# A change to a kernel

A Trainium2 kernel in Tile. Each change is traced through the code before it is run; then its result is given, and at the end why.

## The inputs

From the reference program:

~~~python
D_MODEL = 1024
BATCH = 1
SEQ = 256
DEPTH = 2
GRID_W = 64
CTX_LEN = 256
HEAD_DIM = 64
A_Q_HEADS = 16
A_KV_HEADS = 4
A_GROUP = A_Q_HEADS // A_KV_HEADS
WINDOW = 128
BLOCK = 128
B_HEADS = D_MODEL // (2 * HEAD_DIM)
N_EXPERTS = 16
N_GROUPS = 4
GROUP_SIZE = N_EXPERTS // N_GROUPS
TOP_K = 2
GROUP_SCORE_K = 2
D_EXPERT = D_MODEL // 2
ROPE_THETA = 10000.0
N_A_LAYERS = (DEPTH + 1) // 2
N_B_LAYERS = DEPTH // 2
DEEPNORM_ALPHA = (2 * DEPTH) ** 0.25
DEEPNORM_BETA = (8 * DEPTH) ** -0.25
LN_EPS = 1e-6
SUBLN_EPS = 1e-5
NEG_INF = -1e30
ATTN_SCALE = HEAD_DIM ** -0.5
kernel_name = "hybrid_swa_diffattn_sharedrouter_moe_dit"
F32 = jnp.float32
_drawn_inputs = setup_inputs
def setup_inputs(seed: int = 0) -> dict:
    key = jax.random.key(seed)
    ks = jax.random.split(key, 22)
    def nrm(k, shape, scale):
        return jax.random.normal(k, shape, F32) * scale
    D = D_MODEL
    qa = A_Q_HEADS * HEAD_DIM
    kva = A_KV_HEADS * HEAD_DIM
    dq = B_HEADS * 2 * HEAD_DIM
    return {
        "x": nrm(ks[0], (BATCH, SEQ, D), 1.0),
        "c": nrm(ks[1], (BATCH, D), 1.0),
        "ctx": nrm(ks[2], (BATCH, CTX_LEN, D), 1.0),
        "c_ctx": nrm(ks[3], (D,), 1.0),
        "w_ada": nrm(ks[4], (DEPTH, D, 6 * D), 0.5 * D ** -0.5),
        "b_ada": nrm(ks[5], (DEPTH, 6 * D), 0.02),
        "wqkv_a": nrm(ks[6], (N_A_LAYERS, D, qa + 2 * kva), D ** -0.5),
        "wo_a": nrm(ks[7], (N_A_LAYERS, qa, D), qa ** -0.5 * DEEPNORM_BETA),
        "sink_a": nrm(ks[8], (N_A_LAYERS, A_Q_HEADS), 0.5),
        "wqkv_b": nrm(ks[9], (N_B_LAYERS, D, 3 * dq), D ** -0.5),
        "wo_b": nrm(ks[10], (N_B_LAYERS, dq, D), dq ** -0.5 * DEEPNORM_BETA),
        "lambda_b": nrm(ks[11], (N_B_LAYERS, 4, HEAD_DIM), 0.1),
        "subln_b": 1.0 + nrm(ks[12], (N_B_LAYERS, 2 * HEAD_DIM), 0.02),
        "ln_attn_g": 1.0 + nrm(ks[13], (DEPTH, D), 0.02),
        "ln_attn_b": nrm(ks[14], (DEPTH, D), 0.02),
        "ln_ffn_g": 1.0 + nrm(ks[15], (DEPTH, D), 0.02),
        "ln_ffn_b": nrm(ks[16], (DEPTH, D), 0.02),
        "w_router": nrm(ks[17], (D, N_EXPERTS), D ** -0.5),
        "router_bias": nrm(ks[18], (N_EXPERTS,), 0.01),
        "w_gate": nrm(ks[19], (DEPTH, N_EXPERTS, D, D_EXPERT), D ** -0.5),
        "w_up": nrm(ks[20], (DEPTH, N_EXPERTS, D, D_EXPERT), D ** -0.5),
        "w_down": nrm(ks[21], (DEPTH, N_EXPERTS, D_EXPERT, D), D_EXPERT ** -0.5 * DEEPNORM_BETA),
    }
def setup_inputs(seed=0):
    import zlib
    import numpy as np
    out = dict(_drawn_inputs(seed))
    spreads = {}
    factors = {'b_ada': 3.048,
     'sink_a': 43.319,
     'lambda_b': 5.329,
     'subln_b': 113.424,
     'router_bias': 2.817}
    for name, (base, spread) in spreads.items():
        noise = np.random.default_rng([zlib.crc32(name.encode()), seed]).standard_normal(out[name].shape)
        drawn = base * np.exp(spread * noise) if base else spread * noise
        out[name] = __import__('jax').numpy.asarray(drawn.astype(out[name].dtype))
    for name, factor in factors.items():
        out[name] = (out[name] * factor).astype(out[name].dtype)
    return out
~~~

## The kernel

This version passes the check below. Parts that the changes do not touch are left out, as marked.

~~~python
import math
from contextlib import ExitStack
import concourse.bass as bass
import concourse.tile as tile
from concourse import mybir
from concourse.bass import ds
from concourse._compat import with_exitstack
FT = mybir.dt.float32
FR = mybir.dt.float32r
BF = mybir.dt.bfloat16
I32 = mybir.dt.int32
AF = mybir.ActivationFunctionType
OP = mybir.AluOpType
AX = mybir.AxisListType
D = 1024
NT = 4
# ... lines 17 to 32 left out
C_LOW = 1212
C_QM2 = 1340
# ... lines 35 to 39 left out
NCON = 1438
NPAR = 561
FIXED = (0, 1, 2), (7, 11, 15)
CAPS = (3, 2, 2, 5, 4, 3, 3, 3, 3, 2, 2, 2, 2, 2, 2, 2), (1, 1, 2, 5, 4, 3, 2, 1, 1, 1, 1, 1, 1, 1, 1, 1)
MOST = 16, 12
@with_exitstack
def backbone(ctx: ExitStack, tc: tile.TileContext, xin, cv, consts, params, w_ada, lnrows, wqkv_a, wo_a,
# ... lines 47 to 53 stand in the diff
    psum = ctx.enter_context(tc.tile_pool(name="psum", bufs=2, space=bass.MemoryType.PSUM))
    small = ctx.enter_context(tc.tile_pool(name="small", bufs=4))
    BANKS = {"b": 6, "tp": 2}
    def bank(tag="b"):
        return psum.tile([128, 512], FT, tag=tag, name=tag, bufs=BANKS[tag])
    def after(i, first, reason, wait=True):
        kind = mybir.DependencyClass.Sync if wait else mybir.DependencyClass.NoSync
        tc.add_manual_dep(i.ins, first.ins.name, mybir.DependencyInfo(kind, mybir.DependencyReason.DATA), reason=reason)
    def warm(n):
        if n:
            ps = bank()
            for _ in range(n):
                nc.tensor.matmul(ps[:, :128], ident, ident, start=True, stop=True)
    def show(name, ap):
        if dbg is not None and name in dbg:
            nc.gpsimd.dma_start(dbg[name], ap)
# ... lines 70 to 84 stand in the diff
    state = {"next": 0, "routed": False, "stop": 999, "behind": None}
    used, loads = {}, []
    pools = [[ring, RING, len(stream), None]]
    lent, lists = {}, {}
    def pump(most=99):
        while state["next"] < min(len(stream), state["stop"]) and most > 0:
            for p in pools:
                if p[1] and state["next"] < p[2]:
# ... lines 93 to 97 left out
            key = stream[state["next"]]
# ... lines 99 to 139 left out
    def widen(name, n, last, start=True):
# ... lines 141 to 148 left out
    con = keep.tile([128, NCON], FT, name="con")
    hpools, opools = [tc.tile_pool(name="hpool0", bufs=1)], [tc.tile_pool(name="opool0", bufs=1)]
    H0, O0 = hpools[0].__enter__(), opools[0].__enter__()
    cvr = O0.tile([16, 128], FT, name="cvr", bufs=1)
    X = keep.tile([128, NT, D], FT, name="X")
# ... lines 154 to 166 left out
    colt = par[:, 0:129]
# ... lines 168 to 172 left out
    ident = con[:, C_ID:C_ID + 128]
    ones = con[:, C_ONE:C_ONE + 128]
    tri = con[:, C_TRI:C_TRI + 128]
    mhalf = keep.tile([128, 1], FT, name="mhalf")
    nc.vector.memset(mhalf, -0.5)
    x2D = [tc.dram_tile([512 * 2 // (l + 1), 512], FT, name=f"x2_{l}") for l in range(2)]
# ... lines 179 to 185 stand in the diff
    pc = bank("tp")
    nc.tensor.transpose(pc[:, :16], sl, ident[:16, :16])
    for s in range(2):
        nc.vector.tensor_copy(cst[:, :, s], pc[:, 8 * s:8 * s + 8])
    lam = keep.tile([128, 8], FT, name="lam")
    lscr = O0.tile([128, 64], FT, name="lscr", bufs=1)
    nlam = lam[:, 5:6]
    subg = keep.tile([128, 1], FT, name="subg")
    nc.vector.tensor_scalar(subg, colt[:, 128:129], 1.0 - LAM_INIT, None, op0=OP.mult)
    def lambdas(behind):
        after(nc.vector.tensor_scalar(nsink, nsink, -1.0, None, op0=OP.mult), behind, "less urgent", False)
        for i in range(2):
            m = nc.vector.tensor_tensor(lscr, lamt[:, 128 * i:128 * i + 64], lamt[:, 128 * i + 64:128 * i + 128], op=OP.mult)
            after(m, behind, "less urgent", False)
            nc.vector.tensor_reduce(lam[:, i:i + 1], lscr, op=OP.add, axis=AX.X)
# ... lines 201 to 224 stand in the diff
        g = colt[:, 96 + 8 * l:104 + 8 * l]
        b = colt[:, 112 + 8 * l:120 + 8 * l]
        bt = small.tile([128, 2, 8], FT, name="bt", bufs=1)
# ... lines 228 to 238 stand in the diff
        eng.dma_start(t, src[None, :].to_broadcast([128, D]))
        return t
    def mod_bcast(H, l, z):
        return [row_bcast(H, l, v, z, f"h{i}") for i, v in enumerate((2, 4, 3))]
    def first_rows(H, l):
        return mod_bcast(H, l, 0) + [ln_bcast(H, l, 0, "h3")]
# ... lines 245 to 267 left out
    def project3(pool, ps, hi, lo, w, ts, k0=0, k1=8, between=None):
        steps, split, i = [], None, None
        for k in range(k0, k1):
# ... lines 271 to 283 left out
            steps = []
    def rope(pool, ps, dst, t, nh, both=None):
# ... lines 286 to 311 left out
    def attention_a(A, H, qT):
        kk = [A.tile([128, 4, 512], FR, name=f"kk{i}", bufs=1) for i in range(2)]
        va = A.tile([128, NT, 256], FT, name="va", bufs=1)
        idr = A.tile([128, 128], FR, name="idr", bufs=1)
        nc.scalar.activation(idr, ident, AF.Copy)
        todo = list(rest)
        def next_ada(n=1):
            for _ in range(n):
                if todo:
# ... lines 321 to 326 stand in the diff
            lo = [H.tile([128, 2, 512], FR, name=f"h{p}", bufs=1) for p in range(4)]
            sc = P.tile([128, 2, 8], FT, name="sc1", bufs=1)
            ts = list(range(NT))
            ps = [bank() for _ in ts]
            def scales(i):
                ada(A, 0, 2 + i)
                nc.vector.tensor_scalar(sc[:, :, 4 * i:4 * i + 4], modc[:, 0, :, 8 + 4 * i:12 + 4 * i], 1.0, None, op0=OP.add)
            def ready(k, split, _):
# ... lines 335 to 338 left out
            for i in range(2):
                ada(A, 0, i)
                project3(P, ps, hi, lo, weight("kva", i).rearrange("p (k n) -> p k n", k=4), ts, 4 * i, 4 * i + 4,
                         between=ready)
# ... lines 343 to 368 left out
            def between(s, k):
                if s == 0 and 0 < k < 5:
                    keys(k - 1)
                if k in (2, 4, 6):
                    next_ada()
            for s in range(2):
                ps = [bank() for _ in ts]
                project3(P, ps, hi, lo, weight("qkva", s).rearrange("p (k n) -> p k n", k=8), ts,
                         between=lambda k, *_: between(s, k))
# ... lines 378 to 384 left out
        with tc.tile_pool(name="core", bufs=1) as P:
            return heads_a(P, H, qT, kk, va, idr, next_ada, todo)
    def heads_a(P, H, qT, kk, va, idr, next_ada, todo):
# ... lines 388 to 405 left out
        class Unit:
# ... lines 407 to 436 left out
            def turn(self, kc):
                if kc >= self.nk // 128:
                    return
                pt = bank("tp")
                for g in range(4):
                    nc.tensor.transpose(pt[:, 128 * g:128 * g + 128], self.pr[g][:, 128 * kc:128 * kc + 128], ident)
                pT = P.tile([128, 512], FT, name="pT", bufs=8)
                if kc % 2:
                    nc.vector.tensor_copy(pT, pt)
                else:
                    nc.scalar.activation(pT, pt, AF.Copy)
                self.pT.append(pT)
# ... lines 449 to 472 left out
        for n, key in enumerate(order + [None]):
# ... lines 474 to 499 left out
    def attention_b(P, H, O, L, hi, lo, oT, ps):
        cm = tc.tile_pool(name="half0", bufs=1, side="right", reuse_waits="tile")
        top = tc.tile_pool(name="half1", bufs=1, reuse_waits="tile")
        G = P.tile([128, 2, D], FT, name="rows2", bufs=1)
        for i in range(2):
            nc.sync.dma_start(G[:, i], lnrows[0, 2 + i:3 + i, :].to_broadcast([128, D]))
        F = [cm.__enter__(), top.__enter__()]
# ... lines 507 to 515 left out
        later = []
        def between(s, k, i):
            if later and k >= (2 if s > 1 else 4):
                later.pop(0)(i)
            if s == 4 and k:
                update(k - 1, i)
            if s == 3 and k == 1:
                update(7, i)
            if s == 3 and k > 2 or s in (1, 5):
                heads.step(i)
            if s == 5 and k in (3, 5, 7):
                heads.step(i)
        def turn(i, s, t, q):
            pt = bank("tp")
            for j in range(4):
                tp = nc.tensor.transpose(pt[:, 128 * j:128 * j + 128], q[:, 128 * j:128 * j + 128], ident)
                after(tp, i, "less urgent", False)
            c = slice(128 * t, 128 * t + 128)
            for m in range(2):
                own, other = slice(64 * m, 64 * m + 64), slice(64 - 64 * m, 128 - 64 * m)
                src = pt[own].rearrange("p (j k) -> p j k", j=4)
                if s > 1:
                    x = kk[s % 2]
                    halves(src, x[own, :, m, c], x[other, :, m, c])
                    continue
                x = qh[s % 2]
                for r in (own, other):
                    nc.scalar.activation(x[r, :, m, c], src, AF.Copy, scale=SCALE)
                nc.vector.scalar_tensor_tensor(ql[s % 2][own, :, c], src, SCALE, x[own, :, m, c].bitcast(FT),
                                               op0=OP.mult, op1=OP.subtract)
        for s in SLICES:
            ts = list(range(NT if s > 1 else 2))
            if s != 2:
                ps = [bank() for _ in ts]
                project3(P, ps, hi, lo, weight("qkvb", s).rearrange("p (k n) -> p k n", k=8), ts,
                         between=lambda k, _, i, s=s: between(s, k, i))
# ... lines 552 to 567 left out
    def Heads(P, H, O, L, kk, qh, ql, vb, oT):
        state = {}
        class Unit:
# ... lines 571 to 581 left out
            def score(self, m, behind=None):
                ps = bank()
                f, j = self.f, self.h % 4
                own = slice(64 * m, 64 * m + 64)
# ... lines 586 to 602 left out
            def turn(self, behind=None):
                pt = bank("tp")
                for kc in range(4):
                    x = nc.tensor.transpose(pt[:, 128 * kc:128 * kc + 128], self.pr[:, 0, 128 * kc:128 * kc + 128], ident)
                    if behind:
                        after(x, behind, "less urgent", False)
                self.aT = P.tile([128, 512], FT, name="aT" if self.n < 8 else ("aT", "wh", "wl")[self.n % 3], bufs=2)
                nc.scalar.activation(self.aT, pt, AF.Copy)
# ... lines 611 to 621 left out
        def normed_heads(u, po):
# ... lines 623 to 634 left out
            def rest(behind=None):
                pt = bank("tp")
                for j in range(4):
                    x = nc.tensor.transpose(pt[:, 128 * j:128 * j + 128], od[:, j, :], ident)
                    if behind:
                        after(x, behind, "less urgent", False)
                nc.scalar.activation(oT[:, 4 * s:4 * s + 4, 128 * t:128 * t + 128],
                                     pt.rearrange("p (j k) -> p j k", j=4), AF.Copy, scale=subg)
            return rest
        keys = [(t, 4 * f + h) for f in range(2) for t in range(2) for h in range(4)]
        us, later = [], []
# ... lines 646 to 648 left out
        def steps():
# ... lines 650 to 665 left out
        walk = steps()
# ... lines 667 to 670 left out
        def rest():
            while "over" not in state:
                walk.send(None)
        def run(top):
            rows = first_rows(H, 1)
            for n in range(10, 16 + 3):
# ... lines 677 to 688 left out
                if n > 10:
                    r = us[n - 3].value()
                    if r:
                        later.append((n + 4, r))
            return rows, [r for _, r in later]
        Heads.step, Heads.rest, Heads.run = step, rest, run
        return Heads
    gates = [keep.tile([128, 2, NT], FT, name="gates")] * 2
    ixx = [keep.tile([128, 128], I32, name="ixx")] * 2
    ixy = [keep.tile([128, 128], I32, name="ixy")] * 2
    ixz = [keep.tile([128, 128], I32, name="ixz")] * 2
# ... lines 700 to 708 stand in the diff
        R = Router(P, l, nt)
        stats = {}
        def attended(t):
            z = t // 2
            if t == 2:
                rows[:3] = mod_bcast(H, l, 1)
            st = small.tile([128, 2, 6], FT, name="bst")
            placed = None
            for n in range(2):
                ps = bank()
                for k in range(8):
                    i = nc.tensor.matmul(ps, oT[:, k, 128 * t:128 * t + 128], w[n][:, k, :], start=k == 0, stop=k == 7)
                    if placed:
                        after(i, placed, "more urgent", False)
                        placed = None
                    if k == 1:
# ... lines 725 to 732 stand in the diff
                if n:
                    if t == 0:
                        R.sums()
                    R.turn(t, 0)
                elif t:
                    R.turn(t - 1, 1)
                    normalise(t - 1)
                tm = P.tile([128, 512], FT, name="tm", bufs=2)
                u = X[:, t, 512 * n:512 * n + 512]
                nc.vector.tensor_tensor(tm, ps, rows[0][:, 512 * n:512 * n + 512], op=OP.mult)
                i = nc.vector.scalar_tensor_tensor(u, u, ALPHA, tm, op0=OP.mult, op1=OP.add)
                nc.vector.bn_stats(st[:, n, :], u)
            if t == nt - 1:
# ... lines 746 to 752 stand in the diff
            stats[t] = r, nm, rows[1], rows[2]
            return R.scaled(t, r, nm)
        def normalise(t):
            r, nm, a2, b2 = stats.pop(t)
            x = X[:, t, :]
            h2 = P.tile([128, D], FT, name="h2", bufs=2)
            dst = x2D[l][256 * t:256 * t + 256, :].rearrange("(p s) d -> p s d", s=2)
            if t < nt - 1:
# ... lines 761 to 779 left out
            rows2(nc.gpsimd, slice(512, 768))
            rows2(nc.vector, slice(768, 1024), R.chose)
            nc.scalar.dma_start(dst[:, 1], h2[:, 512:])
        def last(behind):
            x = X[:, nt - 1, :]
            after(nc.vector.tensor_mul(x, x, g), behind, "less urgent", False)
            return nc.vector.tensor_add(x, x, b)
# ... lines 787 to 796 stand in the diff
            self.sel = P.tile([128, nt, 16], FT, name="r_sel", bufs=1)
            self.s = P.tile([128, nt, 16], FT, name="r_s", bufs=1)
            self.lists = bank()
            self.w = P.tile([128, nt // 2, 8, 32], FT, name="r_w", bufs=1)
            self.c = P.tile([128, nt // 2, 32], FT, name="r_c", bufs=1)
            self.off = {}
            self.pend = []
            self.turned = None
# ... lines 805 to 815 left out
        def sm(self, shape, name, dt=FT, bufs=1):
            return self.P.tile([128] + shape, dt, name="r_" + name, bufs=bufs)
# ... lines 818 to 828 left out
        def turn(self, t, n):
            z = t // 2
            hr = self.P.tile([128, 4, 128], FT, name="hr", bufs=2)
            pt = bank("tp")
            for j in range(4):
                self.turned = nc.tensor.transpose(pt[:, 128 * j:128 * j + 128],
                                                  X[:, t, 512 * n + 128 * j:512 * n + 128 * j + 128], ident)
            nc.scalar.activation(hr, pt.rearrange("p (j k) -> p j k", j=4), AF.Copy)
            def logits():
                if n == 0:
                    self.pl = bank()
                pl = self.pl
                for j in range(4):
                    self.logit = nc.tensor.matmul(pl[:, :16], hr[:, j, :], self.w[:, z, 4 * n + j, 0:16],
                                                  start=n == 0 and j == 0, stop=n == 1 and j == 3)
                if n:
                    r, o = self.off.pop(t)
                    nc.vector.scalar_tensor_tensor(self.s[:, t], pl[:, :16], r, o, op0=OP.mult, op1=OP.add)
                    nc.scalar.activation(self.s[:, t], self.s[:, t], AF.Sigmoid)
            self.pend.append(logits)
# ... lines 849 to 857 left out
        def choose(self, t):
            sm = self.sm
# ... lines 860 to 864 left out
            bm = sm([4, 4], "bm")
            nc.vector.scalar_tensor_tensor(bm, rk, 1.5, bg, op0=OP.is_lt, op1=OP.mult)
            gs = sm([1, 4], "gs")
            nc.vector.tensor_reduce(gs[:, 0], bm, op=OP.add, axis=AX.X)
            gr = self.ranks(gs, 1, "g")
            gsel = sm([4], "gsel")
            nc.vector.tensor_scalar(gsel, gr[:, 0], 0.5, None, op0=OP.is_lt)
            gb = gsel[:, :, None].to_broadcast([128, 4, 4])
# ... lines 873 to 884 stand in the diff
            after(i, self.logit if t == self.nt - 1 else self.turned, "more urgent", False)
# ... lines 886 to 891 stand in the diff
                after(i, behind, "less urgent", False)
            ai = sm([2], "ai", I32)
            with nc.allow_low_precision("whole numbers below 8192"):
                nc.vector.tensor_reduce(ai, aw, op=OP.add, axis=AX.X)
            rc = sm([2, 2], "rc", I32)
            nc.vector.tensor_scalar(rc[:, 0], ai, 6, None, op0=OP.arith_shift_right)
            nc.vector.tensor_scalar(rc[:, 1], ai, 63, None, op0=OP.bitwise_and)
            rcf = sm([2, 2], "rcf")
            nc.vector.tensor_copy(rcf, rc)
            for k in range(2):
                oh = sm([2, 128], "oh", bufs=2)
                nc.vector.tensor_scalar(oh[:, 0], con[:, C_I64:C_I64 + 128], rcf[:, 1, k:k + 1], None, op0=OP.is_equal)
                v = C_V + 2 * t + k
                self.lastop = nc.vector.tensor_scalar(oh[:, 1], con[:, C_I128:C_I128 + 128], rcf[:, 0, k:k + 1],
# ... lines 906 to 911 stand in the diff
            return placed
        def weights(self, t, selk):
            sm = self.sm
            sw = sm([2, 16], "sw")
            after(nc.vector.tensor_mul(sw, selk, self.s[:, None, t, :].to_broadcast([128, 2, 16])), self.lastop,
                  "more urgent", False)
            sk = sm([2], "sk")
            nc.vector.tensor_reduce(sk, sw, op=OP.add, axis=AX.X)
# ... lines 920 to 923 left out
        def finish(self, last):
            l, nt = self.l, self.nt
            pl = self.lists[:, :128]
            nx = 24
            wide = "p (e c) -> p e c"
            own = slice(7, None, 4) if l else slice(0, 3)
            pl = pl.rearrange(wide, c=8)[:, own, :]
            ax, ay, az = [lists["fix"][:, i] for i in range(3)]
            nc.vector.tensor_scalar(ay.rearrange(wide, c=8), pl, con[:, C_HM1:C_HM1 + 1], None, op0=OP.add)
            ix = nc.vector.tensor_scalar(ax, ay, 0xffff - 1024, None, op0=OP.bitwise_and)
# ... lines 934 to 956 stand in the diff
                return x[:, :, None].to_broadcast([128, 16, 16])
            iota = con[:, C_I128:C_I128 + 128]
            key, b, q = sm([16], "key"), sm([16, 16], "before"), sm([16], "place")
            i = nc.vector.tensor_add(key, cnt, con[:, C_PREF:C_PREF + 16])
            after(i, behind, "less urgent", False)
            nc.vector.memset(key[:, own], -16.0)
            nc.vector.tensor_tensor(b, each(key), of(key), op=OP.is_gt)
            nc.vector.tensor_reduce(q, b, op=OP.add, axis=AX.X)
# ... lines 965 to 967 left out
            units = sm([16], "units")
            nc.vector.tensor_copy(units[:, 0:3], v[:, 0, own])
            nc.vector.memset(v[:, 0, own], 0.0)
            nc.vector.tensor_copy(v[:, 1], iota[:, :16])
            for i in range(2):
                nc.vector.tensor_tensor(cc, b, each(v[:, i]), op=OP.mult)
                with nc.allow_low_precision("whole numbers up to 16"):
                    nc.vector.tensor_reduce(lists["act"][:, i], cc, op=OP.add, axis=AX.X)
# ... lines 976 to 981 stand in the diff
            nc.vector.tensor_scalar(w, w, 8.0, con[:, C_M8:C_M8 + 1], op0=OP.mult, op1=OP.add)
            nc.vector.tensor_scalar(m, iota, w, None, op0=OP.is_equal)
            p2 = bank()
# ... lines 985 to 997 stand in the diff
            nc.vector.tensor_copy(chf, ch)
            nc.vector.tensor_sub(chf, chf, con[:, C_ST + 16 * l:C_ST + 16 * l + 16])
            nc.vector.tensor_tensor(over, units, con[:, C_CAP + 16 * l:C_CAP + 16 * l + 16], op=OP.is_gt)
            nc.vector.tensor_mul(chf, chf, over)
# ... lines 1002 to 1008 stand in the diff
        for i in range(4):
            b = H.tile([128, D], FT, name=f"h{i}")
            bufs[i], bufs[4 + i] = b[:, :512], b[:, 512:]
        scat = []
        def gather(dst, ix):
            nc.gpsimd.indirect_dma_start(
                out=dst, out_offset=None, in_=x2D[l], in_offset=bass.IndirectOffsetOnAxis(ap=ix, axis=0),
# ... lines 1016 to 1024 left out
        def gate_up(ph, xT, wg, sg, between=None):
# ... lines 1026 to 1034 left out
        def turn(hh, hT, n=2):
            pt = bank("tp")
            for j in range(n):
                nc.tensor.transpose(pt[:, 128 * j:128 * j + 128], hh[:, 128 * j:128 * j + 128], ident)
            nc.vector.tensor_copy(hT[:, :128 * n], pt[:, :128 * n])
# ... lines 1040 to 1055 left out
        def down_end(py, ix, y, inside=False):
            nc.vector.tensor_copy(y, py)
            scatter(y, yD[l], ix, inside)
        def down(py, hT, wd, ix, y, inside=False):
# ... lines 1060 to 1062 left out
        def gate_up32(ph, xT, wg, sg, between=None):
# ... lines 1064 to 1086 left out
        def reach(i, behind=None):
            if 3 <= i < 16:
                t = lists["now"][i] = P.tile([1, 2, 1], I32, name="now", bufs=6)
                x = nc.vector.tensor_copy(t, lists["act"][0:1, :, i - 3:i - 2])
                if behind:
                    after(x, behind, "not yet", False)
        steps = [(i, c, 2 * c + 1 < CAPS[l][i]) for i in range(16) for c in range((CAPS[l][i] + 1) // 2)]
        last = {i: k for k, (i, _, _) in enumerate(steps)}
        most = MOST[l]
        ends = [k for k, (i, _, _) in enumerate(steps) if k == last[i] and (i == most - 1 or i >= most and i % 2)]
        def fetch(k):
# ... lines 1098 to 1118 stand in the diff
            y = P.tile([128, 512], FT, name="y", bufs=2)
            if whole:
                down(bank(), hT, wd, col(1, i, c), y)
            else:
                down32(bank(), hT, wd, col(2, i, c), y)
        def released(k, what):
            i = steps[k][0]
            if k == last[i]:
                for key in [("gu", l, i, 0), ("gu", l, i, 1)] if what == "gu" else [("dn", l, i)]:
                    done(*key)
        def prefetch(k):
            with tc.high_priority(100):
                i, c, _ = steps[k]
# ... lines 1132 to 1137 left out
        def run(ks, xT):
            for k in ks:
                pending = k > ks[0]
                first(k, xT, pending)
                if k < ks[-1]:
                    xT = P.tile([128, 4, 128], FT, name="xT", bufs=2)
                    load_x(bufs[(k + 1) % 8], xT)
                if pending:
                    second(k - 1)
                yield k
            turn(sg, hT, 2 if steps[ks[-1]][2] else 1)
            second(ks[-1])
# ... lines 1150 to 1157 stand in the diff
            if extra and steps[k][:2] == (3, 0):
                extra()
        next(walk, None)
        released(ends[0], "dn")
        for a, b in zip(ends, ends[1:]):
            ks = range(a + 1, b + 1)
            for k in ks:
                prefetch(k)
            xT = P.tile([128, 4, 128], FT, name="xT", bufs=2)
# ... lines 1167 to 1175 left out
        for p in reversed(pools):
            for _ in range(min(p[1], 3 - len(final))):
                final.append(p[0].tile([128, 4096], FT, tag="w", name="w"))
        def beyond(i):
            n = nc.values_load(lists["over"][0:1, i:i + 1], min_val=0,
                               max_val=8 - CAPS[l][i] // 2)
            with tc.If(n > 0):
# ... lines 1183 to 1192 left out
                with tc.For_i(0, n, 1) as c:
# ... lines 1194 to 1197 left out
                    xT = P.tile([128, 4, 128], FT, name="xT", bufs=2)
# ... lines 1199 to 1207 left out
    def gain2(mr, G, z, behind=None):
        first = None
        for h in range(2):
            pg = bank()
            for j in range(4):
                r = 48 * z + 40 + 4 * h + j
                i = nc.tensor.matmul(pg[:, 128 * j:128 * j + 128], ident[:96, r:r + 1].to_broadcast([96, 128]),
                                     mr, start=True, stop=True)
                if behind:
                    after(i, behind, "less urgent")
                first = first or i
            nc.scalar.activation(G[:, z, 512 * h:512 * h + 512], pg, AF.Copy)
        return first
    def last_rows():
        G = ring.tile([128, 4096], FT, tag="w", name="w").rearrange("p (i d) -> p i d", i=4)
# ... lines 1223 to 1225 left out
    def ahead_of_combine():
        F = X[:, 2:4].rearrange("p t d -> p (t d)")
        G, dg, mr = F[:, :D], F[:, D:D + 512].rearrange("p (t k c) -> p t k c", t=2, k=2), F[:96, D + 512:D + 640]
# ... lines 1229 to 1235 left out
    class Combine:
        def __init__(self, P, l, nt, prepared=None):
# ... lines 1238 to 1247 left out
            mr = P.tile([96, 128], FT, name="mr", bufs=1)
# ... lines 1249 to 1264 left out
        def tile(self, t, plain=False):
            Y, g2 = self.Y[t], self.G[:, t // 2]
            st = small.tile([128, 2, 6], FT, name="bst")
            for q in range(2):
                c = slice(512 * q, 512 * q + 512)
                ps = bank()
                for k in range(2):
                    nc.tensor.matmul(ps, self.dg[:, t, k], Y[:, k, c], start=k == 0, stop=k == 1)
                tm = self.P.tile([128, 512], FT, name="tm", bufs=2)
                nc.vector.tensor_mul(tm, ps, g2[:, c])
                u = X[:, t, c]
                nc.vector.scalar_tensor_tensor(u, u, ALPHA, tm, op0=OP.mult, op1=OP.add)
                nc.vector.bn_stats(st[:, q, :], u)
            mv = small.tile([128, 2], FT, name="bmv")
            nc.vector.bn_aggr(mv, st.rearrange("p a b -> p (a b)"))
            r, p = rstd_of(mv[:, 1:2], 1e-6, 1, True)
            self.pows[t] = p
            if plain:
                return mv[:, 0:1], r
            nm = small.tile([128, 1], FT, name="nmr")
            nc.vector.scalar_tensor_tensor(nm, mv[:, 0:1], -1.0, r, op0=OP.mult, op1=OP.mult)
            x = X[:, t, :]
            nc.scalar.activation(x, x, AF.Identity, scale=r, bias=nm)
# ... lines 1288 to 1324 left out
        ps = []
# ... lines 1326 to 1342 left out
        pair(1, 1, 2)
        product(1, 0, 2)
        pair(1, 2, 4)
        product(1, 2, 8)
        return ps
# ... lines 1348 to 1354 stand in the diff
            c = slice(512 * q, 512 * q + 512)
            return X[:, t, c], G[:, 0, c], G[:, 1, c], c
        def store(t, q):
            x, _, _, c = column(t, q)
            (nc.scalar if q else nc.sync).dma_start(out[128 * t:128 * t + 128, c], x)
        x, g, b, _ = column(0, 1)
        nc.gpsimd.tensor_mul(x, x, g)
        after(nc.gpsimd.tensor_add(x, x, b), C.pows[1], "more urgent", False)
        store(0, 1)
        for q in range(2):
            x, g, b, _ = column(1, q)
            nc.vector.scalar_tensor_tensor(x, x, mean, g, op0=OP.subtract, op1=OP.mult)
        for q in range(2):
            x, g, b, _ = column(1, q)
            nc.vector.scalar_tensor_tensor(x, x, r, b, op0=OP.mult, op1=OP.add)
            store(1, q)
        x, g, b, _ = column(0, 0)
        nc.vector.tensor_mul(x, x, g)
        nc.vector.tensor_add(x, x, b)
        store(0, 0)
    H = H0
    oT = O0.tile([128, 8, 512], FT, name="oT")
    with tc.tile_pool(name="atta", bufs=1) as P:
        rows = attention_a(P, H, oT)
# ... lines 1379 to 1385 stand in the diff
    show("n0", nch[0])
    show("ixx0", ixx[0])
# ... lines 1388 to 1394 stand in the diff
            hi = [H.tile([128, 2, 512], FR, name=f"h{p}") for p in range(4)]
            lo = [L.tile([128, 2, 512], FR, name=f"lo{p}") for p in range(4)]
            with tc.tile_pool(name="comb0", bufs=1) as P:
                ps = combine(P, hi, lo)
            show("x2", X)
            oT = X[:, 2:4, :].rearrange("p t d -> p (t d)").rearrange("p (j k) -> p j k", j=8)
            with tc.tile_pool(name="attb", bufs=1, reuse_waits="tile") as P:
# ... lines 1402 to 1414 stand in the diff
    hpools[0].__exit__(None, None, None)
def _consts():
    import numpy as np
    f = np.float32
    c = np.zeros((128, NCON), f)
# ... lines 1420 to 1452 left out
def _layout(x, c, ctx, c_ctx, w_ada, b_ada, wqkv_a, wo_a, sink_a, wqkv_b, wo_b, lambda_b, subln_b,
# ... lines 1454 to 1458 left out
    def rows(v):
# ... lines 1460 to 1493 left out
~~~

## The check

Each version is built for the chip and then run in the instruction-level simulator with its race detector on. The run must end, and the outputs must be finite and agree with the reference within bounds. A version can fail by a data race, a semaphore race, a deadlock, NaN or inf, wrong values, a read of memory that it has not written, or a refusal by the build. The simulator fills memory that was never written with NaN and refuses most reads of bytes that still belong to an earlier tile. Tile gives a tile its slot at its first write; tiles of one tag take their slots in the order in which the code first writes them, while other ready work may be reordered; a deadlock over slots is found when the kernel is built.

## Change 1, to the kernel above

~~~diff
--- before.py
+++ after.py
@@ -47,7 +47,7 @@
              wqkv_b, wo_b, w_gu, w_dn, out, dbg=None):
     nc = tc.nc
     RING, WIDE, WMIX, WMOE, DEEP, EARLY = 2, 3, 2, (2, 1), 2, 1
-    WARM = 10, 3, 20
+    WARM = 20
     WIDE2, WIDE3, WIDE4 = 2, 2, 2
     keep = ctx.enter_context(tc.tile_pool(name="keep", bufs=1))
     ring = ctx.enter_context(tc.tile_pool(name="ring", bufs=RING))
@@ -70,15 +70,16 @@
     stream = []
     stream += [("ada", 0, 2), ("ada", 0, 0), ("kva", 0), ("ada", 0, 3), ("ada", 0, 1), ("kva", 1), ("qkva", 0),
                ("qkva", 1)]
-    rest = [("ada", 0, s) for s in range(4, 12)] + [("ada", 1, s) for s in range(12)]
-    stream += rest + [("woa", 0), ("woa", 1)]
+    rest = [("ada", 0, s) for s in range(4, 12)] + [("ada", 1, s) for s in range(3)]
+    spare = [("ada", 1, s) for s in range(3, 10)], [("ada", 1, s) for s in range(10, 12)]
+    stream += rest + [("woa", 0), ("woa", 1)] + spare[0]
     SLICES = (2, 4, 0, 3, 1, 5)
     def experts(l):
         return [k for i in range(16) for k in (("gu", l, i, 0), ("gu", l, i, 1), ("dn", l, i))]
     stream += experts(0)
     for s in SLICES:
         stream.append(("qkvb", s))
-    stream += [("wob", 0), ("wob", 1)]
+    stream += [("wob", 0), ("wob", 1)] + spare[1]
     stream += experts(1)
     where = {"kva": wqkv_a[2].rearrange("p (h n) -> h p n", h=2), "ada": w_ada, "qkva": wqkv_a, "woa": wo_a, "gu": w_gu, "dn": w_dn, "qkvb": wqkv_b, "wob": wo_b}
     ready = {}
@@ -179,7 +180,10 @@
     yD = [tc.dram_tile([2048, 512], FT, name=f"y_{l}") for l in range(2)]
     modD = [tc.dram_tile([96, 128], FT, name=f"mod{l}") for l in range(2)]
     modc = keep.tile([128, 2, 2, 48], FT, name="modc")
-    cst = O0.tile([128, 8, 32], FT, name="cst")
+    nc.vector.memset(modc, 0.0)
+    pick = keep.tile([128, 2, 2], FT, name="pick")
+    nc.vector.tensor_reduce(pick, ident.rearrange("p (h k r) -> p h r k", h=2, k=2)[:, :, 0:2, :], op=OP.add, axis=AX.X)
+    cst = keep.tile([128, 8, 32], FT, name="cst")
     nc.vector.memset(cst, 0.0)
     sl = O0.tile([16, 128], FT, name="sl", bufs=1)
     nc.scalar.activation(sl, cvr, AF.Silu)
@@ -201,24 +205,33 @@
         nc.scalar.activation(lam[:, 2:4], lam[:, 0:2], AF.Exp)
         nc.vector.tensor_sub(lam[:, 4:5], lam[:, 2:3], lam[:, 3:4])
         nc.vector.tensor_scalar(lam[:, 5:6], lam[:, 4:5], LAM_INIT, -1.0, op0=OP.add, op1=OP.mult)
-    def ada(P, l, s):
+    def ada_sums(l, s):
         w = weight("ada", l, s).rearrange("p (k n) -> p k n", k=8)
         ps = bank()
-        for k in range(8):
-            c = k % 4
-            nc.tensor.matmul(ps[32 * c:32 * c + 32, :], cst[:, k, :], w[:, k, :], start=k < 4, stop=k >= 4,
-                             tile_position=(0, 32 * c))
+        first = None
+        for i in range(4):
+            for c in range(4):
+                h, k = c // 2, 4 * (c % 2) + i
+                x = nc.tensor.matmul(ps[32 * c:32 * c + 32, :256], cst[:, k, :], w[:, k, 256 * h:256 * h + 256],
+                                     start=i == 0, stop=i == 3, tile_position=(0, 32 * c))
+                first = first or x
         done("ada", l, s)
-        tmp = P.tile([128, 512], FT, name="adat", bufs=1)
-        nc.scalar.activation(tmp, ps, AF.Copy)
-        p2 = bank("tp")
-        for j in range(4):
-            nc.tensor.transpose(p2[:, 128 * j:128 * j + 128], tmp[:, 128 * j:128 * j + 128], ident)
-        b = colt[:, 48 * l + 4 * s:48 * l + 4 * s + 4]
-        m = small.tile([128, 2, 4], FT, name="adam")
-        nc.vector.tensor_reduce(m, p2.rearrange("p (j c r) -> p r j c", j=4, c=4)[:, 0:2], op=OP.add, axis=AX.X)
-        nc.vector.tensor_add(modc[:, l, :, 4 * s:4 * s + 4], m, b[:, None, :].to_broadcast([128, 2, 4]))
-    def mod_rows(P, l):
+        return ps, first, x
+    def ada_columns(P, l, s, ps, behind=None):
+        tmp = P.tile([128, 256], FT, name="adat", bufs=2)
+        nc.scalar.activation(tmp, ps[:, :256], AF.Copy)
+        for j in range(2):
+            nc.tensor.matmul(ps[:, 256 + 4 * j:260 + 4 * j], tmp[:, 128 * j:128 * j + 128],
+                             pick.rearrange("p h r -> p (h r)"), start=True, stop=True)
+        b = colt[:, 48 * l + 4 * s:48 * l + 4 * s + 4].rearrange("p (h j) -> p h j", h=2)
+        for z in range(2):
+            i = nc.vector.tensor_tensor(modc[:, l, z, 4 * s:4 * s + 4].rearrange("p (h j) -> p h j", h=2),
+                                        ps[:, 256:264].rearrange("p (j h r) -> p r h j", j=2, h=2)[:, z], b, op=OP.add)
+            if behind:
+                after(i, behind, "less urgent", False)
+    def ada(P, l, s):
+        ada_columns(P, l, s, ada_sums(l, s)[0])
+    def mod_fold(l):
         m = modc[:, l]
         sc2 = m[:, :, 32:40]
         nc.vector.tensor_scalar(sc2, sc2, 1.0, None, op0=OP.add)
@@ -228,11 +241,13 @@
         nc.vector.tensor_mul(bt, sc2, b[:, None, :].to_broadcast([128, 2, 8]))
         nc.vector.tensor_add(m[:, :, 24:32], m[:, :, 24:32], bt)
         nc.vector.tensor_mul(sc2, sc2, g[:, None, :].to_broadcast([128, 2, 8]))
+    def mod_rows(P, l, rows=slice(0, 96)):
+        m = modc[:, l]
         pt = bank("tp")
         nc.tensor.transpose(pt[:96, :128], m.rearrange("p z c -> p (z c)"), ident)
         mr = P.tile([96, 128], FT, name="mr", bufs=1)
         nc.vector.tensor_copy(mr, pt[:96, :128])
-        nc.gpsimd.dma_start(modD[l], mr)
+        nc.gpsimd.dma_start(modD[l][rows], mr[rows])
     def row_bcast(pool, l, v, z, name, eng=nc.gpsimd):
         t = pool.tile([128, D], FT, name=name, bufs=1)
         src = modD[l][48 * z + 8 * v:48 * z + 8 * v + 8, :].rearrange("a b -> (a b)")
@@ -321,6 +336,7 @@
                     _, l, s = todo.pop(0)
                     ada(A, l, s)
                     if s == 11:
+                        mod_fold(l)
                         mod_rows(A, l)
         with tc.tile_pool(name="proj", bufs=1) as P:
             hi = [P.tile([128, 2, 512], FR, name=f"hi{p}", bufs=1) for p in range(4)]
@@ -700,9 +716,30 @@
     nch = [keep.tile([128, 16], I32, name="nch")] * 2
     lists["act"] = con[:, C_M0:C_M0 + 32].bitcast(I32).rearrange("p (a e) -> p a e", a=2)
     lists["now"] = {}
+    lists["cnt"], lists["pls"] = keep.tile([128, 16], FT, name="cnt"), keep.tile([128, 128], FT, name="pls")
     lists["fix"] = con[:, C_M1:C_M1 + 72].bitcast(I32).rearrange("p (a c) -> p a c", a=3)
     lists["over"] = con[:, C_M0 + 32:C_M0 + 49].bitcast(I32)
     def mix_out(P, H, l, oT, name, nt, rows, late=()):
+        todo = list(spare[l])
+        def more(n, behind=None):
+            i = j = None
+            ends = []
+            for _ in range(min(n, len(todo))):
+                _, m, s = todo.pop(0)
+                ps, x, j = ada_sums(m, s)
+                i = i or x
+                ends.append((m, s, ps))
+            if i and behind:
+                after(i, behind, "later", False)
+            def rest(behind=None):
+                for m, s, ps in ends:
+                    ada_columns(P, m, s, ps, behind)
+                    if s == 9:
+                        mod_fold(m)
+                        mod_rows(P, m)
+                    if s == 11:
+                        mod_rows(P, m, slice(40, 48))
+            return j, rest
         w = [weight(name, n).rearrange("p (k n) -> p k n", k=8) for n in range(2)]
         g = rows[3]
         b = ln_bcast(P, l, 1, "lnb")
@@ -725,8 +762,10 @@
                         R.flush()
                         if n and t:
                             R.choose(t - 1)
-                    if n and t and k == 5:
-                        placed = R.place(t - 1)
+                            if not l:
+                                more(1, R.logit)[1]()
+                    if n == 0 and t > 1 and k == 5:
+                        placed = R.place(t - 2)
                 if t == 0 and n == 0:
                     for r in late:
                         r()
@@ -746,7 +785,7 @@
                 done(name, 0)
                 done(name, 1)
             mv = small.tile([128, 2], FT, name="bmv")
-            nc.vector.bn_aggr(mv, st.rearrange("p a b -> p (a b)"))
+            R.aggr = nc.vector.bn_aggr(mv, st.rearrange("p a b -> p (a b)"))
             r = rstd_of(mv[:, 1:2], 1e-6, 1)
             nm = small.tile([128, 1], FT, name="nmr")
             nc.vector.scalar_tensor_tensor(nm, mv[:, 0:1], -1.0, r, op0=OP.mult, op1=OP.mult)
@@ -787,10 +826,15 @@
         for t in range(nt):
             i = attended(t)
         R.turn(nt - 1, 1)
+        R.place(nt - 2, R.aggr)
         R.flush()
         normalise(nt - 1)
-        R.place(nt - 1)
+        x, ends = more(2, R.logit)
+        R.place(nt - 1, None, x, lambda placed: more(1, placed))
+        ends(R.lastop)
         R.finish(last)
+        more(len(todo), R.counted)[1](R.fixed)
+        return R
     class Router:
         def __init__(self, P, l, nt):
             self.P, self.l, self.nt = P, l, nt
@@ -873,12 +917,12 @@
             sel = self.sel
             nc.vector.scalar_tensor_tensor(sel[:, t].rearrange("p (g i) -> p g i", i=4), rk, 1.5, gb,
                                            op0=OP.is_lt, op1=OP.mult)
-            selk = sm([2, 16], "selk")
+            selk = sm([2, 16], "selk", bufs=2)
             for k in range(2):
                 self.chose = nc.vector.scalar_tensor_tensor(selk[:, k].rearrange("p (g i) -> p g i", i=4), rk, float(k), gb,
                                                op0=OP.is_equal, op1=OP.mult)
             self.chosen = selk
-        def place(self, t, behind=None):
+        def place(self, t, behind=None, pe=None, fill=None):
             sm, sel, selk = self.sm, self.sel, self.chosen
             pos = bank()
             i = nc.tensor.matmul(pos[:, :16], ident, con[:, C_E512:C_E512 + 16], start=True, stop=False)
@@ -886,6 +930,9 @@
             for u in range(t):
                 nc.tensor.matmul(pos[:, :16], ones, sel[:, u, :], start=False, stop=False)
             placed = nc.tensor.matmul(pos[:, :16], tri, sel[:, t, :], start=False, stop=True)
+            if pe:
+                after(placed, pe, "later", False)
+            pe, ends = fill(placed) if fill else (None, None)
             aw = sm([2, 16], "aw")
             i = nc.vector.tensor_mul(aw, selk, pos[:, None, :16].to_broadcast([128, 2, 16]))
             if behind:
@@ -906,6 +953,10 @@
                                                       con[:, v:v + 1], op0=OP.is_equal, op1=OP.mult)
                 i = nc.tensor.matmul(self.lists[:, :128], oh[:, 0], oh[:, 1], start=t == 0 and k == 0,
                                      stop=t == self.nt - 1 and k == 1)
+                if pe:
+                    after(i, pe, "later", False)
+            if ends:
+                ends(self.lastop)
             if t < self.nt - 1:
                 self.weights(t, selk)
             self.last = t, selk
@@ -934,23 +985,33 @@
             pcount = bank()
             for t in range(nt):
                 i = nc.tensor.matmul(pcount[:, :16], ones, self.sel[:, t, :], start=t == 0, stop=t == nt - 1)
-            cnt = self.sm([16], "cnt")
+            cnt = lists["cnt"]
             after(nc.vector.tensor_copy(cnt, pcount[:, :16]), self.lastop, "more urgent", False)
             cc = self.sm([16, 16], "cc", bufs=1)
             nc.vector.tensor_tensor(cc, cnt[:, :, None].to_broadcast([128, 16, 16]),
                                     con[:, None, C_C32:C_C32 + 16].to_broadcast([128, 16, 16]), op=OP.is_gt)
             with nc.allow_low_precision("whole numbers up to 16"):
                 after(nc.vector.tensor_reduce(nch[l], cc, op=OP.add, axis=AX.X), ix, "more urgent", False)
-            pls = self.sm([128], "pls", bufs=1)
+            pls = lists["pls"]
             nc.vector.tensor_copy(pls, self.lists[:, :128])
             pz = bank()
-            nc.tensor.matmul(pz[:, :nx].rearrange(wide, c=8), con[:, C_LOW:C_LOW + 128],
-                             pls.rearrange(wide, c=8)[:, own, :], start=True, stop=True)
-            i = nc.vector.tensor_scalar(az, pz[:, :nx], 2.0, con[:, C_QM2:C_QM2 + 1], op0=OP.mult, op1=OP.add)
-            self.active(cnt, cc, pls, last(i), own)
+            self.counted = nc.tensor.matmul(pz[:, :nx].rearrange(wide, c=8), con[:, C_LOW:C_LOW + 128],
+                                            pls.rearrange(wide, c=8)[:, own, :], start=True, stop=True)
+            i = self.fixed = nc.vector.tensor_scalar(az, pz[:, :nx], 2.0, con[:, C_QM2:C_QM2 + 1], op0=OP.mult, op1=OP.add)
+            last(i)
             self.weights(*self.last)
-        def active(self, cnt, cc, pls, behind, own):
-            sm, l = self.sm, self.l
+        def active(self, room, behind):
+            l, used = self.l, [0, 0]
+            cnt, pls = lists["cnt"], lists["pls"]
+            own = slice(7, None, 4) if l else slice(0, 3)
+            def sm(shape, name, dt=FT):
+                n = math.prod(shape)
+                i = 0 if n > 128 else 1
+                v = room[i][:, used[i]:used[i] + n]
+                used[i] += n
+                v = v.bitcast(dt) if dt != FT else v
+                return v.rearrange("p (a b) -> p a b", a=shape[0]) if len(shape) > 1 else v
+            cc = sm([16, 16], "cc")
             def each(x):
                 return x[:, None, :].to_broadcast([128, 16, 16])
             def of(x):
@@ -976,6 +1037,7 @@
             pt = bank("tp")
             nc.tensor.transpose(pt[:, :128], pls, ident)
             lT, m, w = sm([128], "lT"), sm([128], "move"), sm([1], "where")
+            l2 = sm([128], "l2")
             nc.scalar.activation(lT, pt[:, :128], AF.Copy)
             nc.vector.tensor_mul(key, q, con[:, C_E8:C_E8 + 16])
             nc.vector.tensor_reduce(w, key, op=OP.add, axis=AX.X)
@@ -985,13 +1047,13 @@
             nc.tensor.matmul(p2[:, :128], lT, m, start=True, stop=True)
             nc.vector.tensor_scalar(ixy[l], p2[:, :128], con[:, C_HM1:C_HM1 + 1], None, op0=OP.add)
             nc.vector.tensor_scalar(ixx[l], ixy[l], 0xffff - 1024, None, op0=OP.bitwise_and)
-            nc.vector.tensor_copy(lT, p2[:, :128])
+            nc.vector.tensor_copy(l2, p2[:, :128])
             pz = bank()
-            nc.tensor.matmul(pz[:, :128], con[:, C_LOW:C_LOW + 128], lT, start=True, stop=True)
+            nc.tensor.matmul(pz[:, :128], con[:, C_LOW:C_LOW + 128], l2, start=True, stop=True)
             done = nc.vector.tensor_scalar(ixz[l], pz[:, :128], 2.0, con[:, C_QM2:C_QM2 + 1], op0=OP.mult, op1=OP.add)
             i = nc.vector.tensor_copy(units[:, 3:16], lists["act"][:, 0, 0:13])
             after(i, done, "less urgent", False)
-            over, ch, chf = sm([16], "over"), sm([16], "chunks", I32), sm([16], "chunksf")
+            over, ch, chf = key, sm([16], "chunks", I32), sm([16], "chunksf")
             nc.vector.tensor_scalar(chf, units, 1.0, None, op0=OP.add)
             nc.vector.tensor_copy(ch, chf)
             nc.vector.tensor_scalar(ch, ch, 1, None, op0=OP.arith_shift_right)
@@ -1002,7 +1064,7 @@
             nc.vector.tensor_copy(lists["over"][:, 0:16], chf)
             with nc.allow_low_precision("whole numbers up to 128"):
                 nc.vector.tensor_reduce(lists["over"][:, 16:17], chf, op=OP.add, axis=AX.X)
-    def moe(P, H, l, extra=None):
+    def moe(P, H, l, R, extra=None):
         ntok = 512 // (l + 1)
         AHEAD = 5
         bufs = [None] * 8
@@ -1098,21 +1160,22 @@
             if k < len(steps):
                 i, c, _ = steps[k]
                 gather(bufs[k % 8], col(0, i, c))
-        for k in range(AHEAD):
+        own = len([k for k in steps if k[0] < 3])
+        for k in range(own):
             fetch(k)
         widen(f"wide{2 * l + 1}", WMOE[l], ("dn", l, 15))
         xT = P.tile([128, 4, 128], FT, name="xT", bufs=2)
-        warm(WARM[0])
         begun = load_x(bufs[0], xT)
         hT = P.tile([128, 256], FT, name="hT", bufs=1)
         sg = P.tile([128, 256], FT, name="sg", bufs=1)
         nc.scalar.activation(sg, con[:, :256], AF.Copy, scale=0.0)
-        warm(WARM[1])
+        def between():
+            R.active([P.tile([128, 512], FT, name="y", bufs=2) for _ in range(2)], begun)
         def first(k, xT, pending):
             i, c, whole = steps[k]
             wg = [weight("gu", l, i, h) for h in range(2)]
-            between = (lambda: turn(sg, hT, 2 if steps[k - 1][2] else 1)) if pending else None
-            (gate_up if whole else gate_up32)(bank(), xT, wg, sg, between)
+            turned = lambda: turn(sg, hT, 2 if steps[k - 1][2] else 1)
+            (gate_up if whole else gate_up32)(bank(), xT, wg, sg, turned if pending else None if k else between)
         def second(k):
             i, c, whole = steps[k]
             wd = weight("dn", l, i)
@@ -1150,8 +1213,13 @@
         main = range(0, ends[0] + 1)
         walk = run(main, xT)
         for k in main:
+            if k == 0:
+                next(walk)
+                for j in range(own, AHEAD):
+                    fetch(j)
             prefetch(k)
-            next(walk)
+            if k:
+                next(walk)
             if k:
                 released(k - 1, "dn")
             released(k, "gu")
@@ -1348,7 +1416,7 @@
     def final(P, prepared):
         C = Combine(P, 1, 2, prepared)
         G = last_rows()
-        warm(WARM[2])
+        warm(WARM)
         C.tile(0)
         mean, r = C.tile(1, True)
         def column(t, q):
@@ -1379,7 +1447,7 @@
     show("oT", oT)
     widen("wide0", WMIX, ("dn", 0, 15))
     with tc.tile_pool(name="mixa", bufs=1) as P:
-        mix_out(P, H, 0, oT, "woa", NT, rows)
+        R = mix_out(P, H, 0, oT, "woa", NT, rows)
     opools[0].__exit__(None, None, None)
     show("x1", X)
     show("g0", gates[0])
@@ -1388,7 +1456,7 @@
     show("ixy0", ixy[0])
     state["stop"] = stream.index(("dn", 0, 15)) + 1 + EARLY
     with tc.tile_pool(name="moe0", bufs=1) as P:
-        moe(P, H, 0)
+        moe(P, H, 0, R)
     narrow()
     with tc.tile_pool(name="opool1", bufs=1) as O:
         with tc.tile_pool(name="lpool1", bufs=1) as L:
@@ -1402,13 +1470,13 @@
                 rows, late = attention_b(P, H, O, L, hi, lo, oT, ps)
         widen("wide4", WIDE4, ("dn", 1, 15))
         with tc.tile_pool(name="mixb", bufs=1) as P:
-            mix_out(P, H, 1, oT, "wob", 2, rows, late)
+            R = mix_out(P, H, 1, oT, "wob", 2, rows, late)
         show("oT1", oT)
     show("x3", X)
     state["routed"] = True
     prepared = ahead_of_combine()
     with tc.tile_pool(name="moe1", bufs=1) as P:
-        moe(P, H, 1, prepared[2])
+        moe(P, H, 1, R, prepared[2])
     narrow()
     with tc.tile_pool(name="comb1", bufs=1) as P:
         final(P, prepared)
~~~

### Trace

1. The diff in order.
- `WARM` becomes a scalar, and its tuple uses go.
- `rest` stops at `("ada",1,2)`. `spare[0]` holds s=3..9 after `woa`, and `spare[1]` holds s=10,11 after `wob`.
- `modc` is zeroed, `pick` is new, and `cst` moves to `keep`.
- `ada` splits into `ada_sums` and `ada_columns` sharing one "b" bank. `mod_rows` splits into `mod_fold` and a row-sliced DMA.
- `cnt` and `pls` become kept tiles.
- `mix_out` gains `more`. `place` runs one tile later, and `selk` gets two slots.
- `active` moves into `moe`, with scratch in two "y" tiles.
- `fetch` splits at `own`, and `prefetch(0)` follows the first step.

2. Arithmetic of `ada_sums`. With `h, k = c // 2, 4 * (c % 2) + i`, quadrant 0 sums k=0..3 of half 0, quadrant 1 sums k=4..7 of half 0, and quadrants 2 and 3 do the same for half 1. Each quadrant starts at i=0 and stops at i=3. The four groups interleave in one bank, so does a start clear a neighbour's bits? The Trainium skill's PSUM page puts the cleared region at bank × written quadrants, and each output is exactly one quadrant. The groups stay independent.

3. `pick`: p=64h+32k+r with r<2 selects row r of quadrants 2h and 2h+1. The two matmuls write `ps[:, 256+4j:260+4j]` as (h,r). Column chunk 2h+j of the weight lands at `4s+2h+j`, which matches the `(h j)` view of `modc` and `colt`. Rows r≥2 are zero through the `cst` memset, so no NaN is multiplied. The second `start=True` clears bits of columns 256..259, but nothing accumulates there later and the data stays. The ACT read of `ps[:, :256]` feeds `tmp`, which the matmuls need, so PE follows ACT. The vector add has one PSUM input and reads after both matmuls. All legal.

4. Does every ada slice run once, in stream order? Layer 0, nt=4: `more(1)` sits beside `R.choose(t - 1)`, so t=1,2,3 take s=3,4,5. Then `more(2)` takes 6,7, `fill` takes 8, and the last `more(len(todo))` takes 9. That is seven of seven, in stream order. Layer 1: `not l` bars the loop calls, `more(2)` takes 10,11, and the later calls get zero items. There `j` is None, `if i and behind` skips, and `if pe` skips. `ends` is still a function over an empty list.

5. Are columns consumed before they exist? `mod_fold(1)` at s==9 touches columns 24..39, and s=9 ends at 39. `mod_rows` then transposes all 96 rows, columns 40..47 still zero by the new memset rather than NaN. `first_rows(H, 1)` needs columns 16..39, all present. Layer 1's columns 0..15 come from s=0..3, done in attention and at t=1 of the mix. At s==11, rows 40..47 alone are sent. Rows 88..95 of `modD[1]` remain zero. They belong to z=1, and layer 1 finishes two tiles, z = t//2 = 0. `final` uses only `G[:, 0]`. The zero is finite wherever it is read.

6. Weight slots. `woa` 0 and 1 are held to t=3. `widen("wide0", WMIX, …)` runs first, so two further slots pass the ada slices through, each freed by `done("ada", l, s)` right after its matmuls. In layer 1 `WIDE4` gives the same two. The pump's left-out condition is not judged. No printed wait makes an ada slice wait for `woa`'s release while `woa` waits for it.

7. PSUM banks, tag "b", six. The tail of layer 0 holds lists 1, two from `more(2)`, `pos` 1 and the `fill` slice 1, five in all. `placed` is ordered after `x`, the fill's first matmul after `placed`, and the list matmul after the fill. All edges go forward in program order. The vector adds wait on `lastop`, whose producers need `pos` and, through `placed` and `x`, the two banks of `more(2)`, but none of those banks freed. No cycle. In the loop a slice adds one bank beside `ps`, the previous `ps`, `pl` and lists, again at most five; `pos` goes at n=0 and the slice at n=1.

8. Delayed `place`. t=1,n=1 gives choose(0). At t=2,n=0,k=5 comes place(0), and at n=1 choose(1). t=3 gives place(1) and then choose(2). After the loop place(2) uses `chosen` of 2. Does tile 3 get chosen before place(3)? The call inside `normalise` is left out, but `rows2(nc.vector, …, R.chose)` and the order before the change, `normalise` then `place(nt - 1)`, are retained. With nt=2 the sequence is place(0), then place(1). `selk`'s two slots cover choose(3) before the last `weights`. `R.aggr` is set by the last `attended`.

9. `active`'s scratch. Room 0 takes entries above 128: `cc` 256 + `before` 256 = 512, full. Room 1: key 16, place 16, units 16, lT 128, move 128, where 1, l2 128, chunks 16, chunksf 16 = 465. `v` of two rows by 16 makes 497. A separate `over` would give 513, and it is now `key`, whose last value was reduced into `w` earlier. It fits. Lines 965 to 967, which fill `v`, are left out; whether they read an old `cc` value cannot be seen. Every printed use of `cc` in `active` writes it first.

10. "y" slots: two rooms and two bufs, so step 0's `y` waits for `active` to finish. `active` needs `cnt`, `pls`, `ident` and PSUM, none of which depends on `y`. `cnt` and `pls` are written in `finish`, under the same `lists` keys. They outlive the mix pool because they are in `keep`; the Router's own tiles are not read by `active`, since its `sm` is local.

11. Index tables before use. Layer 0: CAPS 3,2,2 give 2+1+1=4 own steps, so `fetch(0..3)` reads only experts 0..2, whose tables are `lists["fix"]`, completed in `finish` by `az`. Layer 1: 1,1,2 give 3. `fetch(4)`, or 3 and 4, comes after `next(walk)`, and `first(0)` hands `between` to `gate_up` (layer 0) or `gate_up32` (layer 1: 1<1 is false). Both accept it; their bodies are left out, but pending steps use the same argument. `reach` reads `lists["act"]`; the first `prefetch` moved behind `next(walk)`. Nine slots in layer 0 and nine in layer 1 reach only expert 2 before that, so no expert ≥3 weight is requested early.

12. Space. `keep` grows by about 1.6 KiB, `cst` leaves `opool0`, and the mix pool gains `adat` 2 KiB and `mr` 512 B while losing `active`'s tiles and `pls`. The total cannot be formed.

13. Weighing. No printed line gives a fault. The riskiest new access is `active`'s scratch in recycled "y" tiles together with `fetch(4)` reading `ixx`. It is closed by `next(walk)` standing before `for j in range(own, AHEAD)`, and by 497 ≤ 512. Residual risk lies in left-out lines (`v`, the pump) and unseen space. The forecast is a pass.

Verdict before the run: it passes the check (chance of passing: 73 in 100).

### Result

The version passed the check.

## Why change 1 passed

A near version deadlocked:

~~~text
DeadlockException: Deadlock detected!
Tile tp_3169 (needed by I-3170, InstMatmult from kernel.py::1082) is waiting for a slot of tag 'tp' (without tag= or offset=, a tile's tag is its name) of pool 'psum' (bufs=2); all of that tag's slots are held by tp_3100, tp_3133.
If the tiles on a line above must be live at the same time, raise bufs= for their tag or give some of them another tag.
  line 1558, in kernel: with tile.TileContext(nc) as tc:
~~~

From that version to this one:

~~~diff
--- before.py
+++ after.py
@@ -184,5 +184,5 @@
     pick = keep.tile([128, 2, 2], FT, name="pick")
     nc.vector.tensor_reduce(pick, ident.rearrange("p (h k r) -> p h r k", h=2, k=2)[:, :, 0:2, :], op=OP.add, axis=AX.X)
-    cst = O0.tile([128, 8, 32], FT, name="cst")
+    cst = keep.tile([128, 8, 32], FT, name="cst")
     nc.vector.memset(cst, 0.0)
     sl = O0.tile([16, 128], FT, name="sl", bufs=1)
~~~

The easiest place to break was the lifetime of `cst`, the stationary operand of every `ada_sums` matmul. Before the change all of `rest` ran inside attention, so `cst` in `O0` was last read before `opools[0].__exit__(None, None, None)`. The change puts `("ada", 1, 10)` and `("ada", 1, 11)` in `spare[1]`. They run in the layer 1 `mix_out`, through `more(2, R.logit)`, long after that exit. `cst = keep.tile([128, 8, 32], FT, name="cst")` keeps the bytes owned until then.

The near version differs only in `O0.tile` there, and its build deadlocked. The deciding rule comes from the code and Tile's release rule: a tile's release depends on all its accessors, so space from a closed pool stays blocked until the last reader. Later pools that take that space would wait for the layer 1 matmuls, and those need the layer 0 experts' results: a cycle.

The message names only tag `tp`: tp_3169 waits while tp_3100 and tp_3133 hold both slots. Likely their copies out write tiles that wait on `cst`'s bytes; the message names neither `cst` nor those tiles. Raising `bufs` as it suggests is not run. The deadlock is found while building, so no program reaches a chip.

The trace in hindsight. The forecast was right. No step examined the risk the near version exposes: steps 1 and 12 only record that `cst` moves, and step 12 treats it as space. Steps 4 and 5 place slices 10 and 11 in layer 1, yet never set that against the exit of `opools[0]`.

Step 10 is false in "step 0's `y` waits for `active` to finish": it needs one free slot of two, and room 0 (`cc`, `before`) has its last printed use at the reduction into `lists["act"]`, before `active` ends.

Step 5 is false as written in "`final` uses only `G[:, 0]`": `column` in `final` reads `G[:, 0, c]` and `G[:, 1, c]` of the tile from `last_rows()`. What stays at z = 0 is the gain in `Combine.tile`, `self.G[:, t // 2]` with t of 0 and 1, so the step's conclusion stands.

The recounts of 7 slices, 512, 497 and 513 words, and 4 and 3 own steps hold. Steps 6, 8, 9 and 11 lean on left-out lines; the pass settles their doubts for the simulator only.

To carry over. When a change moves some calls of a helper to a later phase, list every tile the helper reads and check that its pool is still open at the last call, since a late read holds a closed pool's space.
